# A change to a kernel

A Trainium2 kernel in raw Bass. Each change is traced through the code before it is run; then its result is given, and at the end why.

## The inputs

From the reference program:

~~~python
D_MODEL = 1024
BATCH = 1
SEQ = 256
DEPTH = 2
DEC_BATCH = 8
DEC_SEQ = 1
PAST_LEN = 2048
PAGE_SIZE = 128
RWKV_HEADS = 8
RWKV_HEAD_DIM = 64
RWKV_WIDTH = RWKV_HEADS * RWKV_HEAD_DIM
DECAY_LORA = 64
ICLR_LORA = 64
GATE_LORA = 128
GN_EPS = 64e-5
MLA_HEADS = 8
QK_NOPE_DIM = 64
QK_ROPE_DIM = 32
V_HEAD_DIM = 64
MLA_WIDTH = MLA_HEADS * V_HEAD_DIM
Q_LORA = 256
KV_LORA = 128
ROPE_THETA = 10000.0
MLA_SCALE = (QK_NOPE_DIM + QK_ROPE_DIM) ** -0.5
Q_BLOCK = 128
RWKV_PROJ = 3 * RWKV_WIDTH + DECAY_LORA + ICLR_LORA + GATE_LORA
MLA_PROJ = Q_LORA + KV_LORA + QK_ROPE_DIM
IN_PROJ = RWKV_PROJ + MLA_PROJ
MIX_WIDTH = RWKV_WIDTH + MLA_WIDTH
N_MEM = 256
MEM_HEADS = 4
MEM_HEAD_DIM = D_MODEL // MEM_HEADS
D_FF = 2816
RMS_EPS = 1e-6
kernel_name = 'hymba_rwkv7_mla_macaron_step'
~~~

The reference program's inputs, by name, type and shape:

~~~text
x_prompt: float32 [1, 256, 1024]
x_sample: float32 [8, 1, 1024]
cache_ckv: float32 [2, 160, 128, 128]
cache_krope: float32 [2, 160, 128, 32]
state_wkv: float32 [2, 8, 8, 64, 64]
state_shift: float32 [2, 8, 1792]
cache_mem_k: float32 [2, 8, 256, 4, 256]
cache_mem_v: float32 [2, 8, 256, 4, 256]
page_table: int32 [8, 16]
mem_prompt: float32 [1, 256, 1024]
norm_ffn1: float32 [2, 1024]
ffn1_w_gate: float32 [2, 1024, 2816]
ffn1_w_up: float32 [2, 1024, 2816]
ffn1_w_down: float32 [2, 2816, 1024]
norm_mix: float32 [2, 1024]
w_in: float32 [2, 1024, 2208]
shift_mu: float32 [2, 1792]
rwkv_w0: float32 [2, 512]
rwkv_w_up: float32 [2, 64, 512]
rwkv_a0: float32 [2, 512]
rwkv_a_up: float32 [2, 64, 512]
rwkv_g_up: float32 [2, 128, 512]
rwkv_k_k: float32 [2, 512]
rwkv_k_a: float32 [2, 512]
rwkv_r_k: float32 [2, 8, 64]
rwkv_gn_w: float32 [2, 512]
rwkv_gn_b: float32 [2, 512]
mla_q_norm: float32 [2, 256]
mla_w_uq: float32 [2, 256, 768]
mla_kv_norm: float32 [2, 128]
mla_w_uk: float32 [2, 128, 8, 64]
mla_w_uv: float32 [2, 128, 8, 64]
w_out: float32 [2, 1024, 1024]
norm_cross: float32 [2, 1024]
norm_mem: float32 [2, 1024]
mem_w_q: float32 [2, 1024, 1024]
mem_w_k: float32 [2, 1024, 1024]
mem_w_v: float32 [2, 1024, 1024]
mem_w_o: float32 [2, 1024, 1024]
norm_ffn2: float32 [2, 1024]
ffn2_w_gate: float32 [2, 1024, 2816]
ffn2_w_up: float32 [2, 1024, 2816]
ffn2_w_down: float32 [2, 2816, 1024]
norm_final: float32 [1024]
~~~

## The kernel

This version passes the check below. Parts that the changes do not touch are left out, as marked.

~~~python
from contextlib import ExitStack
import numpy as np
import concourse.bass as bass
from concourse import mybir
ALU = mybir.AluOpType
ACT = mybir.ActivationFunctionType
AX = mybir.AxisListType
F32 = mybir.dt.float32
I32 = mybir.dt.int32
P = 128
DEPTH, D, SEQ, NS = 2, 1024, 256, 8
NT = SEQ + NS
KD = D // P
FF = 2816
KF = FF // P
H, HD = 8, 64
NJ = H // 2
RW = 14
NOPE, ROPE, CL = 64, 32, 128
QT = 2
PAST, PAGE = 2048, 128
JS = PAST // P
# ... lines 23 to 26 left out
MH, MD, NM = 4, 256, 256
MLA_SCALE = (NOPE + ROPE) ** -0.5
MEM_SCALE = MD ** -0.5
RMS_EPS, GN_EPS = 1e-6, 64e-5
DECAY_C = float(np.exp(-0.5))
NEG = -1e30
VEC = {}
for _name, _tiles in (("ffn1", 8), ("mix", 8), ("cross", 8), ("ffn2", 8), ("mem", 8), ("mu", 14), ("w0", 4),
                      ("a0", 4), ("k_k", 4), ("k_a", 4), ("r_k", 4), ("gn_w", 4), ("gn_b", 4), ("q_norm", 2),
                      ("kv_norm", 1)):
    VEC[_name] = (sum(t for _, t in VEC.values()), _tiles)
NV = sum(t for _, t in VEC.values())
# ... lines 39 to 43 left out
NC_ = sum(t for _, t in CON.values())
# ... lines 45 to 49 left out
C_IN, C_OUT, C_Q, C_MEMK, C_MEMV, C_O = 0, 9, 13, 17, 21, 25
# ... lines 51 to 57 left out
class Signal:
    def __init__(self, name, sem, total, where, unit):
        self.name, self.sem, self.unit, self.where = name, sem, unit, where
        self.base, self.per = total
        self.count = {"before": 0, "layer": 0, "after": 0}
    def by(self, instruction, times=1):
        instruction.then_inc(self.sem, self.unit)
        self.count[self.where["phase"]] += times
    def grant(self, engine):
        engine.sem_inc(self.sem, self.unit)
        self.count["before"] += 1
    def at(self, k):
        phase = self.where["phase"]
        if phase == "before":
            return self.sem, self.unit * k
        if phase == "after":
            return self.sem, self.unit * (self.base + DEPTH * self.per + k)
        return self.sem, self.where["layer"] * (self.unit * self.per) + (k + self.base) * self.unit
# ... lines 76 to 78 left out
    def by(self, instruction):
        self.shared.by(instruction)
        self.place = self.shared.count["layer"]
    def at(self, k):
        return self.shared.at(self.place)
# ... lines 84 to 94 left out
        self.engine, self.done = engine, done
    def __call__(self, instruction, signal=None):
        signal = signal or self.done
# ... lines 98 to 102 left out
        self.tensor, self.at, self.end = tensor, start, end
    def take(self, *dims, parts=P):
        n = int(np.prod(dims))
        assert self.at + n <= self.end, (self.at, n, self.end)
        ap = self.tensor[0:parts, self.at:self.at + n]
        self.at += n
        if len(dims) > 1:
            names = "abcd"[:len(dims)]
            ap = ap.rearrange(f"p ({' '.join(names)}) -> p {' '.join(names)}",
                              **{x: d for x, d in zip(names[1:], dims[1:])})
        return ap
def build(nc, t, totals):
# ... lines 115 to 117 left out
    def signal(name):
        if name in MILESTONE_OF:
            if name not in milestones:
                milestones[name] = Milestone(signal(MILESTONE_OF[name]), totals.get(name, 1))
            return milestones[name]
        if name not in signals:
            unit = 16 if "loaded" in name or "spread" in name or name == "stored" else 1
            signals[name] = Signal(name, ctx.enter_context(nc.semaphore(name)), totals.get(name, (0, 0)), where, unit)
        return signals[name]
    def sbuf(name, shape, dtype=F32):
        return ctx.enter_context(nc.sbuf_tensor(name, shape, dtype))
    with ctx:
        ctx.enter_context(nc.allow_non_contiguous_dma("small strided pieces"))
        bank = [ctx.enter_context(nc.psum_tensor(f"bank{i}", [P, 512], F32)) for i in range(8)]
        con = sbuf("con", [P, NC_])
        vectors = sbuf("vectors", [P, DEPTH * NV + KD])
        vec = sbuf("vec", [P, NV])
        ones = sbuf("ones", [P, P])
        xT = sbuf("xT", [P, KD, NT])
# ... lines 137 to 142 stand in the diff
        shift0 = sbuf("shift0", [P, RW, NS])
        small = sbuf("small", [P, NSW])
        spare = sbuf("spare", [P, 1])
        page_table = sbuf("page_table", [1, NS * JS], I32)
        ARENA = 25140
        arena = sbuf("arena", [P, ARENA])
        vec_dram = nc.dram_tensor("sample_vectors", (6, NS, H * HD), F32, kind="Internal").ap()
        out_dram = nc.dram_tensor("sample_outputs", (NS, H * HD), F32, kind="Internal").ap()
        def c(name, *dims):
            at, n = CON[name]
            ap = con[:, at:at + n]
            return ap if not dims else ap.rearrange("p (a b) -> p a b", a=dims[0])
        def v(name, k=0):
            at, _ = VEC[name]
            return vec[:, at + k:at + k + 1]
        def sw(name, **dims):
            at, n = SW[name]
# ... lines 160 to 166 stand in the diff
        r = Region(arena, 0, ARENA)
        p = r.take(RW, NT)
        MIX = r.at
        ptmp = r.take(2, NT + 1)
        diff = r.take(NT)
        cq = r.take(QT, NT)
        kr_raw = r.take(NT)
        qr = r.take(2, NT)
        kr_group_at = r.at
        kr_group = r.take(4, SEQ)
# ... lines 177 to 180 left out
        ckv = r.take(NT)
        kr = r.take(NT)
# ... lines 183 to 185 left out
        ckv_tok = r.take(2, CL)
# ... lines 187 to 189 left out
        s_o = r.take(NS, CL)
        record = [r.take(JS, REC) for _ in range(2)]
# ... lines 192 to 197 stand in the diff
        r = Region(arena, kr_group_at, prob_at)
        s_new = r.take(H, NS, parts=NS)
# ... lines 200 to 208 left out
        AR = r.take(NJ, 2, SEQ)
# ... lines 210 to 231 left out
        iclr = r.take(NJ, NT)
        kk = r.take(NJ, NT)
        w1 = r.take(NJ, NT)
        svb = r.take(6, HD)
        r = Region(ring_a[:].rearrange("p u g k n -> p (u g k n)"), 0, 4 * KD * P)
        S = r.take(32, HD)
# ... lines 238 to 240 left out
        lora = r.take(NT)
# ... lines 242 to 259 left out
        def load_page(engine, loaded, layer, b, j, at, times=1):
# ... lines 261 to 264 left out
        memg = r.take(KD, NM)
        KT = r.take(KD, NM)
        V = r.take(2, D)
# ... lines 268 to 270 left out
        m_prob_t = r.take(MH, 2, SEQ)
        mem_k = r.take(2, KD * NM)
        mem_v = r.take(2, 2 * D)
# ... lines 274 to 279 stand in the diff
        def tp(out, in_, n=P):
            return nc.tensor.transpose(out, in_, ident[0:n, 0:n])
        kept = {}
        def wait_apart(engine, *waits):
            for s, value in waits:
                engine.wait_ge(s, value)
            if engine.engine in kept:
                engine.reg_alu(kept[engine.engine], kept[engine.engine], 16 * 3, ALU.bitwise_and)
# ... lines 288 to 290 left out
        def use_register(engine):
            engine.wait_ge(signal("inputs_loaded").sem, engine.snap(kept[engine.engine]))
        block = ctx.enter_context(nc.Block())
        @block.sync
# ... lines 295 to 305 stand in the diff
                    for u in range(2):
# ... lines 307 to 312 stand in the diff
                        signal(f"down_loaded{u}").by(
                            sp.dma_start(ring_b[:, u], down[layer, 2 * i + u]), KD // 2)
                    if f == 0:
                        for b in range(2):
                            for n in range(4):
                                j = 4 * i + n
                                load_page(sp, signal(f"past_loaded{b}"), layer, b, j,
                                          record[b][:, bass.ds(j, 1), :].rearrange("p a f -> p (a f)"), KD // 2)
# ... lines 321 to 325 left out
            def blocks(layer):
                for n in range(C_BLOCKS):
                    if n == C_OUT:
                        for b in range(2, NS):
                            sp.wait_ge(*(signal("pv_ready").at(b - 2) if b > 2 else signal("proj_ready").at(18)))
                            sp.sem_inc(signal("record_free").sem, 1)
# ... lines 332 to 336 left out
                        sp.wait_ge(*signal("pv_ready").at(6))
                        sp.sem_inc(signal("record_free").sem, 1)
                    sp.wait_ge(*(used(n - C_SLOTS) if n >= C_SLOTS else signal("cross_ready").at(0)))
# ... lines 340 to 348 left out
        def _(pool):
            chain = Chain(pool, signal("pool_step"))
            stored = signal("stored")
# ... lines 352 to 354 left out
            with pool.Fori(0, DEPTH) as layer:
                where["layer"] = layer
                wait_apart(pool, signal("mix_added").at(0),
# ... lines 358 to 360 left out
                wait_apart(pool, signal("ckv_ready").at(1),
# ... lines 362 to 366 left out
                wait_apart(pool, signal("shifted").at(RW))
# ... lines 368 to 372 left out
                for n in range(6):
                    src = vec_dram[n].rearrange("b (h k) -> (b h) k", h=H)
                    src = src.rearrange("p (o k) -> p o k", o=1).broadcast_to([NS * H, 2, HD])
# ... lines 376 to 378 left out
                wait_apart(pool, stored.at(3))
# ... lines 380 to 382 left out
                    return ap.rearrange("p (o n) -> p o n", o=1).broadcast_to([P, H, CHUNK])
# ... lines 384 to 389 stand in the diff
                    chain(nc.gpsimd.tensor_tensor(XT[T], compact(T), mask(c("lvl", LEVELS)[:, 0, :]), ALU.mult))
                    chain(nc.gpsimd.tensor_tensor(XT[T], XT[T], mask(c("eye")), ALU.add), signal("xt_begun"))
# ... lines 392 to 402 left out
                wait_apart(pool, stored.at(4))
                wait_apart(pool, signal("z_out").at(4))
                stored.by(pool.dma_start(t["o_wkv"][layer], Z[4].rearrange("p (j v) -> p j v", j=NJ)))
                wait_apart(pool, stored.at(5))
# ... lines 407 to 418 left out
                wait_apart(pool, signal("mix_added").at(KD))
# ... lines 420 to 422 left out
                wait_apart(pool, signal("kt_out").at(KD))
# ... lines 424 to 430 left out
                wait_apart(pool, stored.at(7))
            use_register(pool)
            where["phase"] = "after"
            wait_apart(pool, signal("final_ready").at(1))
            stored.by(pool.dma_start(t["y"], hT[:]))
            wait_apart(pool, stored.at(1))
        @block.tensor
        def _(pe):
# ... lines 439 to 459 stand in the diff
                        at = f * (KD // 2) + i
                        pe.wait_ge(*signal(f"down_loaded{u}").at(at + 1))
                        pe.wait_ge(*signal(f"ffn_added{u}").at(at))
                        for k in range(KF):
                            last = mm(bank[4 + u][:, 0:NT], ring_b[:, u, k, :], hidden[:, k, :], k == 0, k == KF - 1)
                        signal(f"down_used{u}").by(last, KD // 2)
# ... lines 466 to 468 left out
            def project(first, tile, n, rhs, ready, width=NT, h=None):
                blk = first + tile // 2
                if tile % 2 == 0:
# ... lines 472 to 479 stand in the diff
            def gate(n):
                if n == 0:
                    pe.wait_ge(*signal("small_loaded").at(2))
                    pe.wait_ge(*signal("kr_ready").at(1))
                    pe.wait_ge(*signal("lora_ready").at(2))
                if n >= 2:
                    pe.wait_ge(*signal("wa_out").at(n - 1))
                i, j = n % 2, n // 2
                signal("wa_ready").by(mm(bank[6 + n % 2][:, 0:NT], sw("wa_up")[64 * i:64 * i + 64, j * P:j * P + P],
                                         lora[64 * i:64 * i + 64, :]))
            def key_norm(j):
                if j == 0:
                    pe.wait_ge(*signal("kk_squared").at(1))
                if j < 2:
                    pe.wait_ge(*signal("wa_out").at(7 + j))
                else:
# ... lines 496 to 511 stand in the diff
                        gate(2 * n - 17)
# ... lines 513 to 516 left out
                pe.wait_ge(*signal("proj_out").at(18))
# ... lines 518 to 523 left out
                pe.wait_ge(*signal("ckv_ready").at(1))
# ... lines 525 to 694 left out
            def add(out, lhsT, rhs, start=False, stop=False):
# ... lines 696 to 702 left out
            def solve():
# ... lines 704 to 715 left out
                def turn(T, kind, b):
                    src = (AR[:, :, 0, :], Bt, Kt, p[:, 8:12, :])[kind]
# ... lines 718 to 839 left out
            def mix_out():
# ... lines 841 to 851 left out
                for n in range(KD):
                    if n >= 4:
                        pe.wait_ge(*signal("mix_added").at(n - 3))
# ... lines 855 to 873 stand in the diff
                    b, T = n, n % 2
# ... lines 875 to 951 left out
                for n in range(KD):
                    if n >= 4:
# ... lines 954 to 960 stand in the diff
                signal(name).grant(pe)
# ... lines 962 to 980 stand in the diff
            for u in range(2):
                pe.wait_ge(*signal(f"part_added{u}").at(0))
            sum_squares()
        @block.scalar
        def _(act):
            chain = Chain(act, signal("act_step"))
            def run(out, in_, func=ACT.Copy, done=None, **more):
                chain(nc.scalar.activation(out, in_, func, **more), signal(done) if done else None)
            def root(ap):
                k = signal("root_ready").count[where["phase"]] + 1
                act.wait_ge(*signal("inverse_ready").at(k))
                run(ap, ap, ACT.Sqrt, "root_ready")
            def root_of_norm(width=NT):
                run(spare[:, 0:1], spare[:, 0:1], ACT.Sqrt)
                root(rstd[:, 0:width])
            def ffn(f):
# ... lines 997 to 1038 stand in the diff
                for h in range(H):
                    act.wait_ge(*signal("qlat_ready").at(h + 1))
                    run(qlat[:, h, :], bank[h % 4][:, 0:NT], done="qlat_out")
                def exponentials(u):
# ... lines 1043 to 1045 left out
                    for i in range(nh):
                        row = prob[:, u % 2, i * n:i * n + n]
                        run(row, row, ACT.Exp, "exp_ready" if i == nh - 1 else None, scale=MLA_SCALE,
                            bias=stat[:, 2 * (u % 2), i:i + 1], accum_out=stat[:, 2 * (u % 2) + 1, i:i + 1])
# ... lines 1050 to 1058 left out
                def shares(b):
# ... lines 1060 to 1062 left out
                    run(s_prob[:, b % 2, :], bank[0][:, 0:512], ACT.Exp, "s_exp_ready", scale=MLA_SCALE,
                        bias=s_bias[:, b:b + 1], accum_out=s_sum[:, b:b + 1])
# ... lines 1065 to 1090 left out
            def rwkv():
                act.wait_ge(*signal("sample_out").at(1))
                act.wait_ge(*signal("stored").at(3))
# ... lines 1094 to 1132 left out
                run(e2.rearrange("p a b -> p (a b)"), oT_flat, ACT.Square, "gn_squared")
# ... lines 1134 to 1136 left out
                run(spare[:], spare[:], ACT.Sqrt)
                root(e2.rearrange("p a b -> p (a b)"))
# ... lines 1139 to 1149 stand in the diff
                def rows(n):
                    return m_rows[:, 2 * n:2 * n + 2, :].rearrange("p b m -> p (b m)")
# ... lines 1152 to 1181 left out
                for n in range(4):
                    act.wait_ge(*signal("mo_turned").at(n + 1))
                    for b in range(2):
                        run(o[:, :, SEQ + 2 * n + b].rearrange("p (h t) -> p t h", t=2),
                            bank[2 + n][:, 256 * b:256 * b + 256].rearrange("p (t h x) -> p t h x", t=2, h=MH)[:, :, :, 0],
# ... lines 1187 to 1196 stand in the diff
                root_of_norm()
                ffn(0)
# ... lines 1199 to 1201 left out
                cross()
# ... lines 1203 to 1207 left out
        def _(dve):
            chain = Chain(dve, signal("dve_step"))
            def out_of(done):
                return signal(done) if done else None
            def tt(out, a, b, op, done=None):
                chain(nc.vector.tensor_tensor(out, a, b, op), out_of(done))
            def ts(out, a, s1, op0, s2=None, op1=None, done=None):
                if op1 is None:
                    chain(nc.vector.tensor_scalar(out, a, s1, None, op0), out_of(done))
                else:
                    chain(nc.vector.tensor_scalar(out, a, s1, s2, op0, op1), out_of(done))
            def stt(out, a, s, b, op0, op1, done=None):
                chain(nc.vector.scalar_tensor_tensor(out=out, in0=a, scalar=s, in1=b, op0=op0, op1=op1), out_of(done))
            def copy(out, a, done=None):
                chain(nc.vector.tensor_copy(out, a), out_of(done))
# ... lines 1223 to 1233 left out
                return ap.rearrange("p a b -> p (a b)")
            def root_of_inverse(ap):
# ... lines 1236 to 1312 stand in the diff
                    if n in (9, 11):
                        for i in range(n - 9, n - 7):
                            dve.wait_ge(*signal("kk_norm").at(i + 1))
                            ts(w2[:, i, :], bank[6 + i % 2][:, 0:NT], 1e-24, ALU.max, done="kk_norm_out")
                    if 9 <= n < 13:
# ... lines 1318 to 1323 stand in the diff
                    chain(nc.vector.tensor_tensor_scan(cum[:, j, :], c("keep"), logw[:, j, 0:SEQ], 0.0,
                                                       ALU.mult, ALU.add))
                dve.wait_ge(*signal("ckv_turned").at(1))
                copy(ckv_tok.rearrange("p a b -> p (a b)"), bank[6][:, 0:256])
# ... lines 1328 to 1332 left out
                dve.wait_ge(*signal("iclr_ready").at(1))
# ... lines 1334 to 1362 left out
                def key_vectors():
                    dve.wait_ge(*signal("root_ready").at(signal("inverse_ready").count["layer"]))
# ... lines 1365 to 1451 left out
            def rwkv():
                dve.wait_ge(*signal("omla_out").at(NJ))
                dve.wait_ge(*signal("stored").at(3))
# ... lines 1455 to 1528 left out
                for j in range(NJ):
                    ts(e2[:, j, :], bank[j][:, 0:NT], 1.0 / HD, ALU.mult, GN_EPS, ALU.add)
                root_of_inverse(flat(e2))
                dve.wait_ge(*signal("gate_out").at(1))
                for j in range(NJ):
                    stt(oT[:, j, :], oT[:, j, :], v("gn_w", j), e2[:, j, :], ALU.mult, ALU.mult)
# ... lines 1535 to 1553 stand in the diff
                def row_maxima(u):
# ... lines 1555 to 1557 left out
                    ts(m_st[:, 2 + u, 0:2], m_st[:, 2 + u, 0:2], -MEM_SCALE, ALU.mult, done="m_max_ready")
# ... lines 1559 to 1569 left out
                tt(m_rows, m_rows, last_dim(m_st[:, 0, :], P, NS, NM), ALU.subtract, "ms_less_max")
                dve.wait_ge(*signal("ms_exp_ready").at(1))
                total(m_st[:, 1, :], m_rows)
                chain(nc.vector.reciprocal(m_st[:, 1, :], m_st[:, 1, :]))
                tt(m_rows, m_rows, last_dim(m_st[:, 1, :], P, NS, NM), ALU.mult, "ms_prob_ready")
                clear(squares)
# ... lines 1576 to 1581 stand in the diff
                clear(bank[n][:])
# ... lines 1583 to 1610 stand in the diff
    con = np.zeros((P, NC_), np.float32)
    def put(name, a):
        at, n = CON[name]
        con[:, at:at + n] = a.reshape(P, n)
# ... lines 1615 to 1640 left out
def kernel(**inputs):
# ... lines 1642 to 1698 left out
    ckv, kr = got["o_ckv"].transpose(0, 2, 1), got["o_krope"].transpose(0, 2, 1)
# ... lines 1700 to 1708 left out
~~~

## The check

Each version is built for the chip and then run in the instruction-level simulator with its race detector on. The run must end, and the outputs must be finite and agree with the reference within bounds. A version can fail by a data race, a semaphore race, a deadlock, NaN or inf, wrong values, a read of memory that it has not written, or a refusal by the build. The simulator fills memory that was never written with NaN and refuses most reads of bytes that still belong to an earlier tile.

## Change 1, to the kernel above

~~~diff
--- before.py
+++ after.py
@@ -137,6 +137,7 @@
         hT = sbuf("hT", [P, KD, NT])
         sq = sbuf("sq", [P, KD, NT])
         rstd = sbuf("rstd", [P, NT])
+        next_gain = sbuf("next_gain", [P, KD])
         ring_a = sbuf("ring_a", [P, 2, 2, KD, P])
         ring_b = sbuf("ring_b", [P, 2, KF, P])
         ring_c = sbuf("ring_c", [P, C_SLOTS, 2 * D])
@@ -160,7 +161,7 @@
             ap = small[:, at:at + n]
             return ap.rearrange(f"p ({' '.join(dims)}) -> p {' '.join(dims)}", **dims) if dims else ap
         ident = c("ident")
-        squares, mem_squares = sq[:, 2, :], sq[:, 3, :]
+        squares, mem_squares, mem_r = sq[:, 2, :], sq[:, 3, :], sq[:, 4, 0:NM]
         r = Region(arena, 0, ARENA)
         hidden = r.take(KF, NT)
         silu = r.take(2, NT)
@@ -192,6 +193,7 @@
         r = Region(arena, prob_at, prob_at + 5 * 512)
         qn = r.take(NJ, NT)
         qr_raw = r.take(2, NT)
+        mla_r = r.take(2, NT)
         r = Region(arena, MIX, MIX + 2 * (NT + 1) + NT + QT * NT + NT)
         s_prob = r.take(2, 512)
         s_pt = r.take(2, JS, H)
@@ -274,6 +276,7 @@
         m_rows = r.take(NS, NM)
         m_pt = r.take(NS, 2, MH)
         m_st = r.take(8, 8)
+        hx = o
         oT = mixT[:, 0:NJ, :]
         def mm(out, lhsT, rhs, start=True, stop=True):
             return nc.tensor.matmul(out, lhsT, rhs, start=start, stop=stop)
@@ -295,11 +298,9 @@
         def _(sp):
             where["phase"] = "before"
             loaded = signal("inputs_loaded")
-            loaded.by(sp.dma_start(con[:], t["constants"]))
             loaded.by(sp.dma_start(vectors[:], t["vectors"]))
             loaded.by(sp.dma_start(xT[:], t["x"]))
-            signal("table_loaded").by(sp.dma_start(page_table[:], t["page_table"]))
-            sp.wait_ge(*signal("table_loaded").at(1))
+            loaded.by(sp.dma_start(page_table[:], t["page_table"]))
             def ffn(f, layer):
                 gu, down = t[f"ffn{f + 1}_gu"], t[f"ffn{f + 1}_down"]
                 with sp.Fori(0, KF // 2) as i:
@@ -307,6 +308,7 @@
                         sp.wait_ge(*signal(f"gu_used{u}").at(f * (KF // 2) + i))
                         signal(f"gu_loaded{u}").by(
                             sp.dma_start(ring_a[:, u], gu[layer, 2 * i + u]), KF // 2)
+                sp.wait_ge(loaded.sem, 16 * 3)
                 with sp.Fori(0, KD // 2) as i:
                     for u in range(2):
                         sp.wait_ge(*signal(f"down_used{u}").at(f * (KD // 2) + i))
@@ -384,6 +386,7 @@
                 def keep_level(T, n):
                     signal("level_ready").by(
                         nc.gpsimd.tensor_tensor(Ml[T], compact(T), mask(c("lvl", LEVELS)[:, n, :]), ALU.mult))
+                wait_apart(pool, (signal("constants_loaded").sem, 16))
                 for T in range(2):
                     wait_apart(pool, signal("mb_out").at(T + 1))
                     keep_level(T, 1)
@@ -439,21 +442,36 @@
             def sum_squares(into=6, memory=False):
                 signal("sumsq_ready").by(mm(bank[into][:, 0:NT], ones[:], mem_squares if memory else squares))
             def ffn(f):
-                wait_apart(pe, signal("h_ready").at(6 * f + 1))
-                with pe.Fori(0, KF // 2) as i:
+                def gate_of(u, at, times, first=False):
+                    pe.wait_ge(*signal(f"gu_loaded{u}").at(at + 1))
+                    pe.wait_ge(*signal(f"gate_scaled{u}").at(at))
+                    for k in range(KD):
+                        if first:
+                            pe.wait_ge(*signal("h_ready").at((24 if f else 0) + k + 1 - KD))
+                        last = mm(bank[u][:, 0:NT], ring_a[:, u, 0, k, :], hT[:, k, :], k == 0, k == KD - 1)
+                    signal(f"gate_ready{u}").by(last, times)
+                def up_of(u, at, times):
+                    pe.wait_ge(*signal(f"hidden_ready{u}").at(at))
+                    for k in range(KD):
+                        last = mm(bank[2 + u][:, 0:NT], ring_a[:, u, 1, k, :], hT[:, k, :], k == 0, k == KD - 1)
+                    signal(f"gu_used{u}").by(last, times)
+                at = f * (KF // 2)
+                if f:
+                    pe.wait_ge(*signal("cross_added").at(5))
+                gate_of(0, at, 1, True)
+                if f:
+                    pe.wait_ge(*signal("squares_added").at(3 * KD))
+                else:
                     for u in range(2):
-                        at = f * (KF // 2) + i
-                        pe.wait_ge(*signal(f"gu_loaded{u}").at(at + 1))
-                        pe.wait_ge(*signal(f"silu_ready{u}").at(at))
-                        for k in range(KD):
-                            if k == KD // 2:
-                                pe.wait_ge(*signal("h_ready").at(6 * f + 2))
-                            last = mm(bank[u][:, 0:NT], ring_a[:, u, 0, k, :], hT[:, k, :], k == 0, k == KD - 1)
-                        signal(f"gate_ready{u}").by(last, KF // 2)
-                        pe.wait_ge(*signal(f"hidden_ready{u}").at(at))
-                        for k in range(KD):
-                            last = mm(bank[2 + u][:, 0:NT], ring_a[:, u, 1, k, :], hT[:, k, :], k == 0, k == KD - 1)
-                        signal(f"gu_used{u}").by(last, KF // 2)
+                        pe.wait_ge(*signal(f"part_added{u}").at(0))
+                sum_squares()
+                up_of(0, at, 1)
+                gate_of(1, at, 1)
+                up_of(1, at, 1)
+                with pe.Fori(1, KF // 2) as i:
+                    for u in range(2):
+                        gate_of(u, at + i, KF // 2 - 1)
+                        up_of(u, at + i, KF // 2 - 1)
                 wait_apart(pe, *(signal(f"hidden_ready{u}").at((f + 1) * (KF // 2)) for u in range(2)))
                 with pe.Fori(0, KD // 2) as i:
                     for u in range(2):
@@ -472,8 +490,8 @@
                     block_of(blk)
                 w = ring_c[:, blk % C_SLOTS, :].rearrange("p (u k n) -> p u k n", u=2, k=KD)
                 for k in range(KD):
-                    if h and tile == 0 and k % (KD // 2) == 0:
-                        pe.wait_ge(*signal("h_ready").at(h + 2 * k // KD))
+                    if h is not None and tile == 0:
+                        pe.wait_ge(*signal("h_ready").at(h + k + 1))
                     last = mm(bank[n][:, 0:width], w[:, tile % 2, k, :], rhs[:, k, 0:width], k == 0, k == KD - 1)
                 signal(ready).by(last)
                 return last
@@ -496,16 +514,22 @@
                     pe.wait_ge(*signal("kk_norm_out").at(j - 1))
                 signal("kk_norm").by(mm(bank[6 + j % 2][:, 0:NT], c("blk"), w2[:, j, :]))
             def mixing():
+                pe.wait_ge(signal("constants_loaded").sem, 16)
                 for n in range(18):
                     if n >= 4:
                         pe.wait_ge(*signal("proj_out").at(n - 3))
-                    project(C_IN, n, n % 4, hT, "proj_ready", h=3)
+                    project(C_IN, n, n % 4, hT, "proj_ready", h=0)
+                    if n == 0:
+                        for u in range(2):
+                            pe.wait_ge(*signal(f"part_added{u}").at(KD // 2))
+                        sum_squares()
                     if n == 5:
                         pe.wait_ge(*signal("mla_sq_ready").at(2))
                         for k in range(QT):
                             last = mm(bank[4][:, 0:NT], ones[:], sq[:, k, :], k == 0, k == QT - 1)
                         signal("mla_sum_ready").by(last)
                         signal("mla_sum_ready").by(mm(bank[5][:, 0:NT], ones[:], sq[:, QT, :]))
+                        pe.wait_ge(*signal("proj_out").at(4))
                         signal("rot_ready").by(mm(bank[6][:, 0:NT], c("rot"), kr_raw))
                     if 9 <= n < 13:
                         gate(2 * n - 18)
@@ -855,19 +879,20 @@
                         half(n, 0)
                     signal("mix_ready").by(half(n, 1))
             def cross():
-                pe.wait_ge(*signal("squares_added").at(KD))
-                pe.wait_ge(*signal("mix_added").at(KD))
-                sum_squares(5)
                 for n in range(KD):
                     if n >= 4:
                         pe.wait_ge(*signal("mq_out").at(n - 3))
-                    if n == 6:
+                    if n == 5:
                         pe.wait_ge(*signal("squares_added").at(2 * KD))
                         sum_squares(memory=True)
-                    project(C_Q, n, n % 4, hT, "mq_ready", h=5)
+                    project(C_Q, n, n % 4, hx, "mq_ready", h=KD)
+                    if n == 0:
+                        pe.wait_ge(*signal("squares_added").at(KD))
+                        pe.wait_ge(*signal("mix_added").at(KD))
+                        sum_squares(5)
                 pe.wait_ge(*signal("memg_ready").at(1))
                 for n in range(KD):
-                    pe.wait_ge(*signal("mq_out" if n < 4 else "kt_out").at(KD if n < 4 else n - 3))
+                    pe.wait_ge(*signal("mq_out" if n < 4 else "kt_out").at(n + 5 if n < 4 else n - 3))
                     project(C_MEMK, n, n % 4, memg, "kt_ready", NM)
                 pe.wait_ge(*signal("kt_out").at(KD))
                 for n in range(8):
@@ -954,7 +979,6 @@
                         pe.wait_ge(*signal("cross_added").at(n - 3))
                     project(C_O, n, n % 4, o, "cross_ready")
             where["phase"] = "before"
-            pe.wait_ge(*signal("inputs_loaded").at(3))
             pe.wait_ge(*signal("ones_ready").at(1))
             keep_register(pe)
             for name in 'gu_used0 gu_used1 down_used0 down_used1 cross_ready'.split():
@@ -962,19 +986,11 @@
             where["phase"] = "layer"
             with pe.Fori(0, DEPTH) as layer:
                 where["layer"] = layer
-                for u in range(2):
-                    pe.wait_ge(*signal(f"part_added{u}").at(0))
-                sum_squares()
                 ffn(0)
-                for u in range(2):
-                    pe.wait_ge(*signal(f"part_added{u}").at(KD // 2))
-                sum_squares()
                 mixing()
                 rwkv()
                 mix_out()
                 cross()
-                pe.wait_ge(*signal("squares_added").at(3 * KD))
-                sum_squares()
                 ffn(1)
             use_register(pe)
             where["phase"] = "after"
@@ -997,42 +1013,31 @@
                 with act.Fori(0, KF // 2) as i:
                     for u in range(2):
                         at = f * (KF // 2) + i
-                        act.wait_ge(*signal(f"gate_ready{u}").at(at + 1))
-                        act.wait_ge(*signal(f"hidden_ready{u}").at(at))
+                        act.wait_ge(*signal(f"gate_scaled{u}").at(at + 1))
                         signal(f"silu_ready{u}").by(
-                            nc.scalar.activation(silu[:, u, :], bank[u][:, 0:NT], ACT.Silu), KF // 2)
+                            nc.scalar.activation(silu[:, u, :], silu[:, u, :], ACT.Silu), KF // 2)
             def mixing():
-                dest = [cq[:, 0, :], cq[:, 1, :], ckv, kr_raw]
-                for n in range(18):
-                    act.wait_ge(*signal("proj_ready").at(n + 1))
-                    if n >= 6:
-                        act.wait_ge(*signal("shifted").at(n - 5))
-                    run(dest[n] if n < 4 else ptmp[:, n % 2, 1:NT + 1], bank[n % 4][:, 0:NT], done="proj_out")
-                    if n == 3:
-                        run(sq[:, 0:QT, :].rearrange("p a b -> p (a b)"), cq.rearrange("p a b -> p (a b)"),
-                            ACT.Square, "mla_sq_ready")
-                        run(sq[:, QT, :], ckv, ACT.Square, "mla_sq_ready")
-                    if n == 5:
-                        root(rstd[:])
-                        root(rstd[:])
-                    if n == 6:
-                        run(lora[0:64, :], p[0:64, 12, :], ACT.Tanh, "lora_ready")
-                        run(lora[64:P, :], p[64:P, 12, :], ACT.Copy, "lora_ready")
-                    if 9 <= n < 13:
-                        for i in range(2 * n - 18, 2 * n - 16):
-                            act.wait_ge(*signal("wa_ready").at(i + 1))
-                            run((iclr if i % 2 else w1)[:, i // 2, :], bank[6 + i % 2][:, 0:NT], done="wa_out")
-                    if n == 12:
+                act.wait_ge(*signal("proj_out").at(3))
+                run(sq[:, 0:QT, :].rearrange("p a b -> p (a b)"), cq.rearrange("p a b -> p (a b)"),
+                    ACT.Square, "mla_sq_ready")
+                run(sq[:, QT, :], ckv, ACT.Square, "mla_sq_ready")
+                root(mla_r[:, 0, :])
+                root(mla_r[:, 1, :])
+                act.wait_ge(*signal("shifted").at(1))
+                run(lora[0:64, :], p[0:64, 12, :], ACT.Tanh, "lora_ready")
+                run(lora[64:P, :], p[64:P, 12, :], ACT.Copy, "lora_ready")
+                for i in range(2 * NJ):
+                    act.wait_ge(*signal("wa_ready").at(i + 1))
+                    run((iclr if i % 2 else w1)[:, i // 2, :], bank[6 + i % 2][:, 0:NT], done="wa_out")
+                    if i == 5:
                         act.wait_ge(*signal("kk_raw").at(1))
                         run(w2.rearrange("p a b -> p (a b)"), kk.rearrange("p a b -> p (a b)"), ACT.Square, "kk_squared")
-                    if n == 14:
-                        for j in range(NJ):
-                            run(w1[:, j, :], w1[:, j, :], ACT.Sigmoid, bias=v("w0", j),
-                                done="decay_ready" if j == NJ - 1 else None)
-                    if n == 15:
-                        for j in range(NJ):
-                            run(iclr[:, j, :], iclr[:, j, :], ACT.Sigmoid, bias=v("a0", j),
-                                done="iclr_ready" if j == NJ - 1 else None)
+                for j in range(NJ):
+                    run(w1[:, j, :], w1[:, j, :], ACT.Sigmoid, bias=v("w0", j),
+                        done="decay_ready" if j == NJ - 1 else None)
+                for j in range(NJ):
+                    run(iclr[:, j, :], iclr[:, j, :], ACT.Sigmoid, bias=v("a0", j),
+                        done="iclr_ready" if j == NJ - 1 else None)
                 for j in range(NJ + 2):
                     act.wait_ge(*signal("q_ready").at(j + 1))
                     run(qn[:, j, :] if j < NJ else qr_raw[:, j - NJ, :], bank[j][:, 0:NT], done="q_out")
@@ -1139,11 +1144,7 @@
             oT_flat = oT.rearrange("p a b -> p (a b)")
             def cross():
                 root_of_norm()
-                for n in range(KD):
-                    if n == 6:
-                        root(rstd[:, 0:NM])
-                    act.wait_ge(*signal("mq_ready").at(n + 1))
-                    run(q[:, n, :], bank[n % 4][:, 0:NT], done="mq_out")
+                root(mem_r)
                 for n in range(KD):
                     act.wait_ge(*signal("kt_ready").at(n + 1))
                     run(KT[:, n, :], bank[n % 4][:, 0:NM], done="kt_out")
@@ -1187,10 +1188,9 @@
                             done="mo_out" if b else None)
             where["phase"] = "before"
             act.wait_ge(*signal("inputs_loaded").at(3))
+            signal("constants_loaded").by(act.dma_start(con[:], t["constants"]))
             act.wait_ge(*signal("ones_ready").at(1))
             run(spare[:], ones[:, 0:1])
-            for name in 'silu_ready0 silu_ready1'.split():
-                signal(name).grant(act)
             where["phase"] = "layer"
             with act.Fori(0, DEPTH) as layer:
                 where["layer"] = layer
@@ -1236,77 +1236,79 @@
                 k = signal("inverse_ready").count[where["phase"]] + 1
                 chain(nc.vector.reciprocal(ap, ap), signal("inverse_ready"))
                 dve.wait_ge(*signal("root_ready").at(k))
-            def inverse_rms(out, sums, n, eps):
-                ts(out, sums, 1.0 / n, ALU.mult, eps, ALU.add)
+            def stats(n, out, width=NT, into=6):
+                dve.wait_ge(*signal("sumsq_ready").at(n))
+                ts(out, bank[into][:, 0:width], 1.0 / D, ALU.mult, RMS_EPS, ALU.add)
                 root_of_inverse(out)
-            def norm(n, gain, src, dst, done, width=NT, into=6, halves=True):
-                dve.wait_ge(*signal("sumsq_ready").at(n))
-                ts(rstd[:, 0:width], bank[into][:, 0:width], 1.0 / D, ALU.mult, RMS_EPS, ALU.add)
-                root_of_inverse(rstd[:, 0:width])
-                for k in range(KD):
-                    stt(dst[:, k, 0:width], src[:, k, 0:width], gain(k), rstd[:, 0:width], ALU.mult, ALU.mult,
-                        done if k == KD - 1 or k == KD // 2 - 1 and halves else None)
             def add_square(src, into, part):
                 n = src.shape[-1]
                 tt(sq[:, part, 0:n], src, src, ALU.mult)
                 tt(into[:, 0:n], into[:, 0:n], sq[:, part, 0:n], ALU.add, "squares_added")
-            def ffn(f):
-                wait_apart(dve, signal("h_ready").at(6 * f + 2))
+            def ffn(f, gain):
+                stats(4 * f + 1, rstd[:])
+                wait_apart(dve, signal("h_ready").at(24 if f else 0))
                 with dve.Fori(0, KF // 2) as i:
                     for u in range(2):
                         at = f * (KF // 2) + i
+                        dve.wait_ge(*signal(f"gate_ready{u}").at(at + 1))
+                        dve.wait_ge(*signal(f"hidden_ready{u}").at(at))
+                        signal(f"gate_scaled{u}").by(
+                            nc.vector.tensor_tensor(silu[:, u, :], bank[u][:, 0:NT], rstd[:], ALU.mult), KF // 2)
                         dve.wait_ge(*signal(f"silu_ready{u}").at(at + 1))
                         dve.wait_ge(*signal(f"gu_used{u}").at(at + 1))
                         signal(f"hidden_ready{u}").by(
                             nc.vector.tensor_tensor(hidden[:, 2 * i + u, :], silu[:, u, :], bank[2 + u][:, 0:NT],
                                                     ALU.mult), KF // 2)
                 clear(squares)
-                wait_apart(dve, signal("h_ready").at(6 * f + 2))
-                with dve.Fori(0, KD // 2) as i:
-                    for u in range(2):
-                        at = f * (KD // 2) + i
-                        dve.wait_ge(*signal(f"down_used{u}").at(at + 1))
-                        signal(f"ffn_added{u}").by(
-                            nc.vector.scalar_tensor_tensor(out=xT[:, 2 * i + u, :], in0=bank[4 + u][:, 0:NT],
-                                                           scalar=0.5, in1=xT[:, 2 * i + u, :], op0=ALU.mult,
-                                                           op1=ALU.add), KD // 2)
-                        dve.wait_ge(*signal(f"ffn_added{u}").at(at + 1))
-                        signal(f"part_ready{u}").by(
-                            nc.vector.tensor_tensor(sq[:, u, :], xT[:, 2 * i + u, :], xT[:, 2 * i + u, :],
-                                                    ALU.mult), KD // 2)
-                        dve.wait_ge(*signal(f"part_ready{u}").at(at + 1))
-                        signal(f"part_added{u}").by(
-                            nc.vector.tensor_tensor(squares, squares, sq[:, u, :], ALU.add), KD // 2)
-                        dve.wait_ge(*signal(f"part_added{u}").at(at + 1))
-                for u in range(2):
-                    dve.wait_ge(*signal(f"ffn_added{u}").at((f + 1) * (KD // 2)))
+                for n in range(KD):
+                    u, at = n % 2, f * (KD // 2) + n // 2
+                    dve.wait_ge(*signal(f"down_used{u}").at(at + 1))
+                    stt(sq[:, u, :], bank[4 + u][:, 0:NT], 0.5, rstd[:], ALU.mult, ALU.mult, f"ffn_added{u}")
+                    tt(xT[:, n, :], xT[:, n, :], sq[:, u, :], ALU.add)
+                    ts(hT[:, n, :], xT[:, n, :], gain(n), ALU.mult, done="h_ready")
+                    tt(sq[:, u, :], xT[:, n, :], xT[:, n, :], ALU.mult)
+                    tt(squares, squares, sq[:, u, :], ALU.add, f"part_added{u}")
             def mixing():
+                dve.wait_ge(signal("constants_loaded").sem, 16)
                 for u in range(2):
                     clear(ptmp[:, u, 0:1])
                 clear(kr_group.rearrange("p a b -> p (a b)"))
                 clear(qr_group.rearrange("p a b c -> p (a b c)"))
-                dve.wait_ge(*signal("mla_sum_ready").at(1))
-                inverse_rms(rstd[:], bank[4][:, 0:NT], QT * P, RMS_EPS)
+                stats(2, rstd[:])
+                def evict(n):
+                    dve.wait_ge(*signal("proj_ready").at(n + 1))
+                    tt((cq[:, 0, :], cq[:, 1, :], ckv, kr_raw)[n] if n < 4 else ptmp[:, n % 2, 1:NT + 1],
+                       bank[n % 4][:, 0:NT], rstd[:], ALU.mult, "proj_out")
+                for n in range(4):
+                    evict(n)
+                rooted = signal("root_ready").at(signal("inverse_ready").count["layer"] + 1)
+                rooted_too = signal("root_ready").at(signal("inverse_ready").count["layer"] + 2)
+                for i, n in enumerate((QT * P, CL)):
+                    dve.wait_ge(*signal("mla_sum_ready").at(i + 1))
+                    ts(mla_r[:, i, :], bank[4 + i][:, 0:NT], 1.0 / n, ALU.mult, RMS_EPS, ALU.add)
+                    chain(nc.vector.reciprocal(mla_r[:, i, :], mla_r[:, i, :]), signal("inverse_ready"))
+                evict(4)
+                evict(5)
+                dve.wait_ge(*rooted)
                 for k in range(QT):
-                    stt(cq[:, k, :], cq[:, k, :], v("q_norm", k), rstd[:], ALU.mult, ALU.mult,
+                    stt(cq[:, k, :], cq[:, k, :], v("q_norm", k), mla_r[:, 0, :], ALU.mult, ALU.mult,
                         "cq_ready" if k else None)
-                dve.wait_ge(*signal("mla_sum_ready").at(2))
-                inverse_rms(rstd[:], bank[5][:, 0:NT], CL, RMS_EPS)
-                stt(ckv, ckv, v("kv_norm"), rstd[:], ALU.mult, ALU.mult, "ckv_ready")
+                dve.wait_ge(*rooted_too)
+                stt(ckv, ckv, v("kv_norm"), mla_r[:, 1, :], ALU.mult, ALU.mult, "ckv_ready")
                 dve.wait_ge(*signal("rot_ready").at(1))
                 tt(kr, kr_raw, c("cos"), ALU.mult)
                 tt(diff, bank[6][:, 0:NT], c("sin"), ALU.mult)
                 tt(kr, kr, diff, ALU.add, "kr_ready")
-                for g in range(4):
-                    copy(kr_group[32 * g:32 * g + 32, g, :], kr[32 * g:32 * g + 32, 0:SEQ])
                 dve.wait_ge(*signal("small_loaded").at(2))
                 for n, j in enumerate(MIXED):
-                    dve.wait_ge(*signal("proj_out").at(5 + n))
                     src = ptmp[:, n % 2, :]
                     tt(diff[:, 0:SEQ], src[:, 0:SEQ], src[:, 1:SEQ + 1], ALU.subtract)
                     tt(diff[:, SEQ:NT], shift0[:, j, :], src[:, SEQ + 1:NT + 1], ALU.subtract)
                     stt(p[:, j, :], diff, v("mu", j), src[:, 1:NT + 1], ALU.mult, ALU.add)
                     copy(shift_out[:, j, :], src[:, SEQ:NT + 1], "shifted")
+                    if n == 0:
+                        for g in range(4):
+                            copy(kr_group[32 * g:32 * g + 32, g, :], kr[32 * g:32 * g + 32, 0:SEQ])
                     if NJ <= j < 2 * NJ:
                         i = j - NJ
                         ts(kk[:, i, :], kc[:, i, :], v("k_k", i), ALU.mult, done="kk_raw" if i == NJ - 1 else None)
@@ -1318,6 +1320,8 @@
                         i = n - 9
                         chain(nc.vector.reciprocal(w2[:, i, :], w2[:, i, :]),
                               signal("inverse_ready") if i == NJ - 1 else None)
+                    if n + 6 < 18:
+                        evict(n + 6)
                 dve.wait_ge(*signal("decay_ready").at(1))
                 ts(flat(logw), flat(w1), -DECAY_C, ALU.mult, done="logw_ready")
                 for j in range(NJ):
@@ -1535,19 +1539,33 @@
                     stt(oT[:, j, :], oT[:, j, :], v("gn_b", j), bonus[:, j, :], ALU.add, ALU.add)
                     tt(oT[:, j, :], oT[:, j, :], gate[:, j, :], ALU.mult, "rwkv_mixed")
                 clear(squares)
+                dve.wait_ge(*signal("stored").at(5))
                 for n in range(KD):
                     dve.wait_ge(*signal("mix_ready").at(n + 1))
                     tt(xT[:, n, :], xT[:, n, :], bank[4 + n % 4][:, 0:NT], ALU.add, "mix_added")
+                    ts(hx[:, n, :], xT[:, n, :], v("cross", n), ALU.mult, done="h_ready")
                     add_square(xT[:, n, :], squares, n % 2)
             def cross():
-                dve.wait_ge(*signal("stored").at(5))
-                norm(3, lambda k: v("cross", k), xT, hT, "h_ready", into=5)
+                stats(3, rstd[:], into=5)
                 clear(mem_squares)
                 dve.wait_ge(*signal("mem_loaded").at(1))
-                for k in range(KD):
-                    add_square(memg[:, k, :], mem_squares, k % 2)
-                dve.wait_ge(*signal("stored").at(5))
-                norm(4, lambda k: v("mem", k), memg, memg, "memg_ready", NM, halves=False)
+                for n in range(KD):
+                    if n < KD // 2:
+                        for k in (2 * n, 2 * n + 1):
+                            add_square(memg[:, k, :], mem_squares, k % 2)
+                    dve.wait_ge(*signal("mq_ready").at(n + 1))
+                    tt(q[:, n, :], bank[n % 4][:, 0:NT], rstd[:], ALU.mult, "mq_out")
+                    if n == 4:
+                        dve.wait_ge(*signal("sumsq_ready").at(4))
+                        ts(mem_r, bank[6][:, 0:NM], 1.0 / D, ALU.mult, RMS_EPS, ALU.add)
+                        rooted = signal("root_ready").at(signal("inverse_ready").count["layer"] + 1)
+                        chain(nc.vector.reciprocal(mem_r, mem_r), signal("inverse_ready"))
+                    if n in (5, 6):
+                        if n == 5:
+                            dve.wait_ge(*rooted)
+                        for k in range(4 * (n - 5), 4 * (n - 5) + 4):
+                            stt(memg[:, k, :], memg[:, k, :], v("mem", k), mem_r, ALU.mult, ALU.mult,
+                                "memg_ready" if k == KD - 1 else None)
                 for n in range(8):
                     dve.wait_ge(*signal("v_ready").at(n + 1))
                     copy(V[:, n % 2, (n // 2) * 256:(n // 2) * 256 + 256], bank[4 + n % 2][:, 0:256], "v_out")
@@ -1576,6 +1594,7 @@
                 for n in range(KD):
                     dve.wait_ge(*signal("cross_ready").at(n + 1))
                     tt(xT[:, n, :], xT[:, n, :], bank[n % 4][:, 0:NT], ALU.add, "cross_added")
+                    ts(hT[:, n, :], xT[:, n, :], v("ffn2", n), ALU.mult, done="h_ready")
                     add_square(xT[:, n, :], squares, n % 2)
             where["phase"] = "before"
             for n in range(6):
@@ -1583,28 +1602,29 @@
             chain(nc.vector.memset(ones[:], 1.0), signal("ones_ready"))
             dve.wait_ge(*signal("inputs_loaded").at(3))
             keep_register(dve)
+            for k in range(KD):
+                ts(hT[:, k, :], xT[:, k, :], vectors[:, k:k + 1], ALU.mult, done="h_ready")
             clear(squares)
             for k in range(KD):
                 add_square(xT[:, k, :], squares, k % 2)
-            for name in 'part_added0 part_added1 hidden_ready0 hidden_ready1 ffn_added0 ffn_added1 mix_added cross_added'.split():
+            for name in 'part_added0 part_added1 gate_scaled0 gate_scaled1 hidden_ready0 hidden_ready1 ffn_added0 ffn_added1 mix_added cross_added'.split():
                 signal(name).grant(dve)
             where["phase"] = "layer"
             with dve.Fori(0, DEPTH) as layer:
                 where["layer"] = layer
                 copy(vec[:], vectors[:, bass.ds(layer * NV, NV)])
-                norm(1, lambda k: v("ffn1", k), xT, hT, "h_ready")
-                ffn(0)
-                norm(2, lambda k: v("mix", k), xT, hT, "h_ready")
+                copy(next_gain[:], vectors[:, bass.ds(layer * NV + NV, KD)])
+                ffn(0, lambda k: v("mix", k))
                 mixing()
                 rwkv()
                 cross()
-                norm(5, lambda k: v("ffn2", k), xT, hT, "h_ready")
                 dve.wait_ge(*signal("stored").at(7))
-                ffn(1)
+                ffn(1, lambda k: next_gain[:, k:k + 1])
             use_register(dve)
             where["phase"] = "after"
-            norm(1, lambda k: vectors[:, DEPTH * NV + k:DEPTH * NV + k + 1], xT, hT, "final_ready",
-                 halves=False)
+            stats(1, rstd[:])
+            for k in range(KD):
+                tt(hT[:, k, :], hT[:, k, :], rstd[:], ALU.mult, "final_ready" if k == KD - 1 else None)
     return ({name: (s.count["before"], s.count["layer"]) for name, s in signals.items()}
             | {name: m.place for name, m in milestones.items()})
 def lay_out_constants():
~~~

### Trace

1. Hunks, in order.
- `next_gain` [P,8], `mem_r` = `sq[:,4,0:256]`, `mla_r` (528 words after `qn`/`qr_raw`), `hx = o`.
- SP: constants move to the ACT queue (`constants_loaded`), the page table joins `inputs_loaded`, and a wait for 48 is added. Pool gains a constants wait.
- PE ffn: the first trip is peeled, with `gate_scaled{u}` replacing `silu_ready{u}` in the wait and `sum_squares` after the first gate.
- PE mixing, cross and main: per-k `h_ready` waits, sums moved, `mq_out` waits changed, early waits dropped.
- ACT: silu in place; mixing and cross evictions removed.
- DVE: `stats`, scaled evictions, static down loop, gains applied before the norm, `next_gain`, `gate_scaled` grants.

2. Input loading. Three SP DMAs give `inputs_loaded` 3×16 = 48, and waits ask only for the full 48. The Trainium skill says an intermediate count does not prove landing, and none is used. `constants_loaded` contains "loaded", so its unit is 16; one DMA is issued and the waits are for 16. Con users: PE `c("rot")`, `c("blk")` follow the wait in `mixing`; DVE `c("cos")`, `c("keep")` follow its wait; Pool's `c("lvl")` and `c("eye")` follow `wait_apart(... 16)`. SP waits for 48 before the loop holding `load_page`. Pool's opening lines are left out. The removed `table_loaded` has no printed waiter left.

3. `h_ready` counts. Before: 8. Per layer: ffn0 8, `hx` 8, cross 8, ffn1 8, so base 8, per 32. First gate f=0, k=0: 8+0+1-8 = 1; k=7: 8. Layer 1: 33 to 40, against 40 produced. f=1: `24+k+1-8` = 17..24, which are cross's eight. Mixing h=0: 1..8. `C_Q` with h=8: 9..16, the `hx` eight. All match their producers. In a counting pass with empty totals `at` would give a negative value; the builder's view of that is not printed.

4. ffn loop. `gate_scaled` has a grant of 1 and 11 per f. Trip 0: PE waits for 1, fills `bank[u]`, and `gate_ready` gets 1 from the peeled trip plus 10 from the loop, 11 in all. DVE waits `gate_ready.at(1)` and `hidden_ready.at(0)` (grant), writes `silu[u]`; ACT waits `gate_scaled.at(1)`, value 2, so not the grant. DVE then waits `silu_ready.at(1)`, value 1 with no grant, and `gu_used`. Trip 5: PE refills `bank[0]` only at `gate_scaled.at(5)`, after five DVE reads. Trip 10 is the same. Does overwriting `silu[u]` race with the hidden multiply? `dve.wait_ge(*signal(f"hidden_ready{u}").at(at))` closes it.

5. Can the peeled trip lock? DVE needs `sumsq_ready` 1 before scaling. PE does gate 0, then the sum, then up 0, whose `hidden_ready.at(0)` is granted, and gate 1 with its grant. No cycle. For f=1, `cross_added.at(5)` covers n=0..4, so bank 0's second use has been read; the `squares_added` 24 wait follows the last add, freeing banks 1 to 3.

6. Arithmetic. Gate is scaled by `rstd` before Silu; up stays raw; the down result takes `0.5 * rstd`. `rstd` is per token and the down projection linear, so this equals normalising first. `rstd` is not rewritten until `stats(2)`. `next_gain` for layer 0 is at NV, where ffn1 has offset 0; for layer 1 it is at 2·NV, the final eight columns. Final output is gain·x times `rstd`.

7. Down phase. `down_used{u}.at(f*4+n//2+1)` follows PE's matmuls, which the Trainium skill says complete in program order, so overwriting `hT[:,n,:]` is after all gate/up reads. `ffn_added` counts 4 per u and f, as PE expects. `part_added` 4 per u and f: mixing waits `.at(4)`, the next layer's `.at(0)` is base+8. Good.

8. Mixing start. PE projects n=0..3 into banks 0..3, summing after n=0. DVE `stats(2)` then evicts 0..3. ACT waits `proj_out` 3, squares `cq`, and `ckv` into `sq[:,2]`, which is `squares`. Is the sum still reading it? Evictions follow `sumsq_ready` 2, so no. PE n=5 needs `proj_out` 2, then the mla sums go to banks 4 and 5, and rot into bank 6 after `proj_out` 4, by which time `stats` has read bank 6. `kr_raw` is eviction 3, the fourth.

9. Mixing steady state, the likely deadlock. DVE evicts 0..5, handles n=0 from `ptmp[0]`, then evicts 6 into slot 0; slot parity n+6 matches n. Last: n=11 evicts 17; n=12,13 evict none. PE project n needs `proj_out(n-3)`.
At PE n=9 gates 0 and 1 wait on `lora_ready`, fed by `shifted` 1 after DVE n=0. ACT stops at i=5 for `kk_raw` only after `wa_out` 6, exactly what gate 7 needs (`n-1` = 6). So PE passes n=12 without `kk_raw`.
DVE at n=9 waits for `kk_norm` 1 and 2 having evicted 0..14, so `proj_out` is 15, while PE's largest need is 14 at n=17. `key_norm` 2 and 3 need `kk_norm_out` 1 and 2, made in the n=9 body before its eviction. The exact call sites of `key_norm` and the order in `MIXED` are left out; the old ACT waited for `kk_raw` after eviction 12, so it is produced no later than DVE n=8. No cycle appears.

10. Roots. Two mla inverses, then ACT's two `root(mla_r[...])`. `rooted` is count+1 and `rooted_too` count+2, formed before the reciprocals. `mla_r` ends at 1056+528+528 = 2112 of 2560, so it fits and does not touch `qn`.

11. `hx` during `mix_out`. DVE writes `o` while PE still reads `mixT` for later n. Does `o` overlap `mixT`? Both placements are left out. The old code wrote `o` only after attention, so this is newly early. Pool stores up to 5 are waited for explicitly; PE's rwkv reads precede `mix_ready`; ACT's gate precedes `rwkv_mixed`. The printed lines show no overlap, but the placement stays unseen.

12. Cross. PE n=0 writes bank 0, then waits `squares_added` 8 and `mix_added` 8, sums into bank 5, which n=5 of `mix_out` has released. DVE n=0..3 adds eight memory squares and evicts four. PE n=4 needs `mq_out` 1; PE n=5 needs `mq_out` 2 and `squares_added` 16, then the fourth sum goes to bank 6. DVE n=4 takes it, forms `mem_r`; ACT's second root follows in order; gains at n=5 and 6 finish `memg_ready`. K tiles n<4 wait `mq_out` 5..8, the last user of bank n each time. `q` is complete at `mq_out` 8, before attention.
`mem_r` is in `sq[:,4]`, apart from the temporaries 0, 1 and squares 2, 3.

13. Cross end. `hT` is written per tile after `cross_added`; the Q projections read `hx`, not `hT`. The later ACT write to `o` follows attention, behind all Q matmuls. DVE's `silu` and `hidden` writes follow `stored.at(7)`. `sumsq` order 1,2,3,4,5 fits `stats(4*f+1)`.

14. Operands: each new DVE instruction has at most one PSUM input, as the Trainium skill requires; the gain scalars are [P,1] columns.

15. Weighing: counts, banks and the algebra close. The riskiest new access is `hx` in `o` during `mix_out`, guarded by `dve.wait_ge(*signal("stored").at(5))` and `mix_ready`, with `mixT`'s unseen position as the remaining doubt. The forecast is a pass.

Verdict before the run: it passes the check (chance of passing: 80 in 100).

### Result

The version passed the check. It also gave the right result on a Trainium2 chip.

## Why change 1 passed

A near version failed with a data race:

~~~text
PsumBankConflict: PSUM bank conflict (core 0): PE WRITE(bank0) and the earlier DVE READ(bank0) both use PSUM bank 0, partitions 0-31, and nothing orders them: the earlier instruction is DVE instruction #542 and engine PE is only synchronized with DVE instructions through #538.
Prior Instruction I-7816 : DVE TensorTensor wait:S[cross_ready]>=R[DVE_tmp_6872] out=[dt.float32@xT_set+1056:[[2112, 128], [1, 264]]] in=[dt.float32@xT_set+1056:[[2112, 128], [1, 264]], dt.float32@bank0_set:[[512, 128], [1, 264]]] op=AluOpType.add  update:S[cross_added]++1
[cut]
~~~

From that version to this one:

~~~diff
--- before.py
+++ after.py
@@ -457,4 +457,6 @@
                     signal(f"gu_used{u}").by(last, times)
                 at = f * (KF // 2)
+                if f:
+                    pe.wait_ge(*signal("cross_added").at(5))
                 gate_of(0, at, 1, True)
                 if f:
~~~

The easiest place to break is the peeled first gate of `ffn(1)`. `gate_of(0, at, 1, True)` writes `bank[0]` before PE reaches `squares_added.at(3 * KD)`, while DVE may still be adding cross outputs from banks 0 to 3. Before the change, that wait stood ahead of the whole `ffn(1)`.

DVE reads `bank[0]` for n=0 and n=4. The output projection waits `cross_added.at(n - 3)`, so its last wait, at n=7, covers the adds n=0 to 3. The first `h_ready` wait of the gate asks only for n=0. `cross_added` has a grant of 1, so `.at(5)` is 6 in layer 0: five adds, through n=4. Banks 1 to 3 stay untouched until the `squares_added` wait.

The near version lacks the `if f:` wait. Its message shows DVE #542 reading `bank0_set` and `xT_set+1056`; 1056 = 4·264, so n=4. PE is synchronized through #538, four instructions earlier: each n issues four, so that is the add of n=3. The Trainium skill's rule decides: two engines on one PSUM bank and quadrant at once collide, so they must be ordered. The message reports the missing order. The near version on a chip: not run.

The trace in hindsight. The forecast was right. Step 5 decided it: `cross_added.at(5)` "covers n=0..4, so bank 0's second use has been read", and the near version's message names exactly that n=4 read. Step 2 (Pool's opening lines), step 9 (the call sites of `key_norm`, the order in `MIXED`) and step 11 (the places of `o` and `mixT`) rested on left-out lines. The simulator pass shows no reported fault there, and the chip run gave right values, but neither prints the placement. Step 15 ranked `hx` as the riskiest access, while the near run shows the peeled gate's `bank[0]` to be one that breaks without its wait.

To carry over. When a matmul is moved ahead of a wait that covered a whole loop, find the last reader of its own PSUM bank and count, grants included, whether the remaining waits reach that reader.
